# A change to a kernel

A Trainium2 kernel in raw Bass. Each change is traced through the code before it is run; then its result is given, and at the end why.

## The inputs

From the reference program:

~~~python
D_MODEL = 1024
BATCH = 1
SEQ = 256
DEPTH = 2
GMLP_GROUPS = 8
GMLP_GROUP_DIM = 64
GMLP_WIDTH = GMLP_GROUPS * GMLP_GROUP_DIM
CHUNK = 128
MLA_HEADS = 8
QK_NOPE_DIM = 64
QK_ROPE_DIM = 32
V_HEAD_DIM = 64
Q_LORA_RANK = 384
KV_LORA_RANK = 256
QK_HEAD_DIM = QK_NOPE_DIM + QK_ROPE_DIM
MLA_WIDTH = MLA_HEADS * V_HEAD_DIM
ROPE_THETA = 10000.0
Q_BLOCK = 128
IN_SPLITS = (
    GMLP_WIDTH,
    2 * GMLP_WIDTH,
    2 * GMLP_WIDTH + Q_LORA_RANK,
    2 * GMLP_WIDTH + Q_LORA_RANK + KV_LORA_RANK,
    2 * GMLP_WIDTH + Q_LORA_RANK + KV_LORA_RANK + QK_ROPE_DIM,
    2 * GMLP_WIDTH + Q_LORA_RANK + KV_LORA_RANK + QK_ROPE_DIM + D_MODEL,
)
IN_TOTAL = 2 * GMLP_WIDTH + Q_LORA_RANK + KV_LORA_RANK + QK_ROPE_DIM + 2 * D_MODEL
DENSE_FF = 2752
N_EXPERTS = 8
TOP_K = 2
EXPERT_FF = 3584
MOE_BLOCK = 128
N_DENSE = (DEPTH + 1) // 2
N_MOE = DEPTH // 2
EPS = 1e-6
kernel_name = "hybrid_gmlp_mla_moe_block"
_drawn_inputs = setup_inputs
def setup_inputs(seed: int = 0) -> dict:
    key = jax.random.key(seed)
    ks = iter(jax.random.split(key, 32))
    L, D = DEPTH, D_MODEL
    def nrm(shape, scale):
        return jax.random.normal(next(ks), shape, jnp.float32) * scale
    return {
        "x": nrm((BATCH, SEQ, D), 1.0),
        "c": nrm((BATCH, D), 1.0),
        "positions": jnp.broadcast_to(jnp.arange(SEQ, dtype=jnp.int32)[None, :], (BATCH, SEQ)),
        "ada_w": nrm((L, D, 6 * D), D ** -0.5),
        "ada_b": nrm((L, 6 * D), 0.02),
        "norm_mix_pre": 1.0 + nrm((L, D), 0.05),
        "norm_mix_post": 1.0 + nrm((L, D), 0.05),
        "norm_ffn_pre": 1.0 + nrm((L, D), 0.05),
        "norm_ffn_post": 1.0 + nrm((L, D), 0.05),
        "w_in": nrm((L, D, IN_TOTAL), D ** -0.5),
        "gmlp_ln_g": 1.0 + nrm((L, GMLP_WIDTH), 0.05),
        "gmlp_ln_b": nrm((L, GMLP_WIDTH), 0.02),
        "gmlp_ws": nrm((L, GMLP_GROUPS, CHUNK, CHUNK), CHUNK ** -0.5),
        "gmlp_bs": 1.0 + nrm((L, GMLP_GROUPS, CHUNK), 0.02),
        "mla_q_norm": 1.0 + nrm((L, Q_LORA_RANK), 0.05),
        "mla_w_uq": nrm((L, Q_LORA_RANK, MLA_HEADS * QK_HEAD_DIM), Q_LORA_RANK ** -0.5),
        "mla_kv_norm": 1.0 + nrm((L, KV_LORA_RANK), 0.05),
        "mla_w_ukv": nrm((L, KV_LORA_RANK, MLA_HEADS * (QK_NOPE_DIM + V_HEAD_DIM)), KV_LORA_RANK ** -0.5),
        "w_branch_a": nrm((L, GMLP_WIDTH, D), GMLP_WIDTH ** -0.5),
        "w_branch_b": nrm((L, MLA_WIDTH, D), MLA_WIDTH ** -0.5),
        "w_out": nrm((L, D, D), D ** -0.5),
        "ffn_w_gate": nrm((N_DENSE, D, DENSE_FF), D ** -0.5),
        "ffn_w_up": nrm((N_DENSE, D, DENSE_FF), D ** -0.5),
        "ffn_w_down": nrm((N_DENSE, DENSE_FF, D), DENSE_FF ** -0.5),
        "moe_router": nrm((N_MOE, D, N_EXPERTS), D ** -0.5),
        "moe_router_bias": nrm((N_MOE, N_EXPERTS), 0.01),
        "moe_w1": nrm((N_MOE, N_EXPERTS, D, EXPERT_FF), D ** -0.5),
        "moe_w3": nrm((N_MOE, N_EXPERTS, D, EXPERT_FF), D ** -0.5),
        "moe_w2": nrm((N_MOE, N_EXPERTS, EXPERT_FF, D), EXPERT_FF ** -0.5),
    }
def setup_inputs(seed=0):
    import zlib
    import numpy as np
    out = dict(_drawn_inputs(seed))
    spreads = {}
    factors = {'mla_q_norm': 5.888, 'gmlp_ln_b': 2.67}
    for name, (base, spread) in spreads.items():
        noise = np.random.default_rng([zlib.crc32(name.encode()), seed]).standard_normal(out[name].shape)
        drawn = base * np.exp(spread * noise) if base else spread * noise
        out[name] = __import__('jax').numpy.asarray(drawn.astype(out[name].dtype))
    for name, factor in factors.items():
        out[name] = (out[name] * factor).astype(out[name].dtype)
    return out
~~~

## The kernel

This version passes the check below. Parts that the changes do not touch are left out, as marked.

~~~python
from contextlib import ExitStack
import numpy as np
import concourse.bass as bass
from concourse import mybir
P = 128
D = 1024
SEQ = 256
T = SEQ // P
K = D // P
L = 2
GROUPS, GDIM = 8, 64
GW = GROUPS * GDIM
HEADS, NOPE, ROPE, VD = 8, 64, 32, 64
# ... lines 14 to 20 left out
FF_SIZES = (512, 384, 320, 512, 512, 512)
# ... lines 22 to 28 left out
EXPERTS = 8
FF_EXP = 3584
GRP = 512
NG = FF_EXP // GRP
SPARE = 3
# ... lines 34 to 45 left out
i32 = mybir.dt.int32
ALU = mybir.AluOpType
ACT = mybir.ActivationFunctionType
AX = mybir.AxisListType.X
# ... lines 50 to 83 left out
        at = FF_SIZES[:j].count(w)
        for kind in ("fg", "fu"):
# ... lines 86 to 89 left out
WEIGHTS = mixer_chunks(0) + ffn_chunks() + mixer_chunks(1)
CHUNK = {name: s for s, (name, _, _, _) in enumerate(WEIGHTS)}
NW = len(WEIGHTS)
# ... lines 93 to 102 left out
        for a, (_, _, at) in enumerate(ADA_AT):
# ... lines 104 to 129 left out
def spot(kind, g, half=1):
# ... lines 131 to 135 left out
def item_order():
    out = []
    for g in range(NG):
        out += [(spot(kind, g, h), kind, g, h) for kind in ("w1", "w3") for h in range(2)]
        if g:
            out += [(spot("w2", g - 1, h), "w2", g - 1, h) for h in range(2)]
# ... lines 142 to 151 stand in the diff
        small = n in SMALL_AT
        item, g = divmod(at[small], NG)
        out.append((LARGE + item if small else item, g))
        at[small] += 1
    return out
# ... lines 157 to 170 stand in the diff
GATHERED = {i: sum((o >= LARGE) == (i >= LARGE) for o in PREPS[1:p + 1]) for p, i in enumerate(PREPS)}
FINISHED = {i: f + 1 for f, i in enumerate(FINISH)}
# ... lines 173 to 179 stand in the diff
    kin = [o for o in order[:j] if (o >= LARGE) == (i >= LARGE)]
    return kin[-1] if kin else None
def unit_chunk(n, kind, half):
    if kind == "w2":
        n += 1
    return max(6 * n - 2, 0) + {"w1": 0, "w3": 2, "w2": 4 if n < UNITS_ALL else 0}[kind] + half
# ... lines 186 to 189 left out
X_BANK = (1, 3)
CQ_BANK, KR_BANK, V_BANK, U_BANK = (0, 5), (1, 6), (2, 3), (4, 7)
FG_BANK, FU_BANK = (0, 1), (2, 7)
R_BANK = (0, 5)
# ... lines 194 to 200 left out
def build(nc, A, out):
    with ExitStack() as ctx:
        def sb(name, shape, dt=f32):
            return ctx.enter_context(nc.sbuf_tensor(name, shape, dt))
        def sem(name):
            return ctx.enter_context(nc.semaphore(name))
# ... lines 207 to 212 left out
        r4 = sb("r4", [P, 4 * 512])
        r5 = sb("r5", [P, T * HEADS * VD])
        r6 = sb("r6", [P, 2 * HEADS * SEQ])
        r7 = sb("r7", [P, D])
        gate_m = sb("gate_m", [P, D])
        cbc = sb("c_rows", [P, D])
        hTh, hTl = (sb(n, [P, K, SEQ], f32r) for n in ("hT_hi", "hT_lo"))
        bTh, bTl = (sb(n, [P, K, SEQ], f32r) for n in ("bT_hi", "bT_lo"))
# ... lines 221 to 224 left out
        ones = sb("ones", [P, P])
        before = sb("before", [P, P])
        mask = sb("mask", [P, 2 * P])
        slots, slots1 = sb("slots", [P, P]), sb("slots_from_1", [P, P])
# ... lines 229 to 233 left out
        small = sb("small", [P, 4])
# ... lines 235 to 238 left out
        lt_mask = sb("lt_mask", [P, EXPERTS, EXPERTS])
        spare_no = sb("spare_no", [P, SPARE, EXPERTS])
        eidx = sb("expert_idx", [P, EXPERTS])
        pos_tab, gate_tab = (sb(n, [P, T, ITEMS]) for n in ("pos_tab", "gate_tab"))
        pg = sb("pg", [P, T])
# ... lines 244 to 253 stand in the diff
        msy, msx = (sb(n, [P, T, 2]) for n in ("mean_sq_y", "mean_sq_x"))
        ps = ctx.enter_context(nc.psum_tensor("ps", [P, 8, 512], f32))
# ... lines 256 to 267 left out
        S = r4[:, :].rearrange("p (u s) -> p u s", u=4)
# ... lines 269 to 274 left out
        y_exp = r6[:, 0:T * D].rearrange("p (t d) -> p t d", t=T)
# ... lines 276 to 286 left out
        tok_i = r4[:, P + EXPERTS:P + EXPERTS + T].bitcast(i32)
        ang = r4[:, 2 * P:2 * P + T * HALF].rearrange("p (t d) -> p t d", t=T)
        hs = [(r2 if g == NG - 1 else r3)[:, at:at + GRP] for g in range(NG)
              for at in [0 if g == NG - 1 else 1024 + GRP * (g % 2)]]
        h_large = r3[:, 1024:1024 + GRP]
        gate_s, up_s = r2[:, 0:GRP], r2[:, GRP:2 * GRP]
        h_small = r2[:, 1024:1280].rearrange("p (c s) -> p c s", c=4)
# ... lines 294 to 299 stand in the diff
        def x_pair(i):
            if i >= LARGE:
                both = (bTh, bTl)[(i - LARGE) % 2]
                return both[:, :, P:P + HALF_CAP], both[:, :, P + HALF_CAP:2 * P]
            at = slice((i % 2) * P, (i % 2 + 1) * P)
# ... lines 305 to 328 left out
        def col(at, n=1):
# ... lines 330 to 341 left out
        used = sem("used")
# ... lines 343 to 362 left out
        router_full, ex_in, ex_done, sel_ready, count_full, pos_ready, gates_ready, route_ready = (
            sem(n) for n in ("router_full", "ex_in", "ex_done", "sel_ready", "count_full", "pos_ready", "gates_ready",
                             "route_ready"))
        m_pos, m_gath, m_xf, m_xh, m_x = (sem(n) for n in ("m_pos", "m_gath", "m_xf", "m_xh", "m_x"))
        m_gt, m_gtc, m_silu, m_hb, m_t, m_hh, m_h = (sem(n) for n in ("m_gt", "m_gtc", "m_silu", "m_hb", "m_t", "m_hh", "m_h"))
        m_yc, m_sc, m_acc, m_y0 = sem("m_yc"), sem("m_sc"), sem("m_acc"), sem("m_y0")
        xn_ready, xn_out, y_zero = sem("xn_ready"), sem("xn_out"), sem("y_zero")
        first_hot, idx_full, idx_ready = sem("first_hot"), sem("idx_full"), sem("idx_ready")
        xr_full, xr_act, xr_dve = sem("xr_full"), sem("xr_act"), sem("xr_dve")
        bw_ready, bw_full, ov_ready, hot0_ready, x0_act = (sem(n) for n in ("bw_ready", "bw_full", "ov_ready", "hot0_ready", "x0_act"))
# ... lines 373 to 379 stand in the diff
        v_step, v_loop, v_rows = sem("v_step"), sem("v_loop"), sem("v_rows")
        p_step = sem("p_step")
        block = ctx.enter_context(nc.Block())
        @block.sync
        def _(sp):
            sp.dma_start(c_row, A["c"]).then_inc(c_in, 16)
            for t in range(T):
                sp.dma_start(x[:, t, :], A["x"][0, t * P:(t + 1) * P, :]).then_inc(x_in[t], 16)
            def slot_free(r):
                slot, fill, before_ = RING[r]
# ... lines 390 to 396 stand in the diff
                _, t, (a, b), _ = WEIGHTS[s]
                sp.dma_start(early[s], A[t][a, b]).then_inc(early_in[s], 16)
            def first_pair(kk, arrived):
                for s in range(2):
                    _, t, (a, b), e = WEIGHTS[s]
                    at = slice(kk * e // 2, (kk + 1) * e // 2)
                    sp.dma_start(early[s][:, at], A[t][a, b][:, at]).then_inc(arrived[s], 16)
            for r, (kind, n, q) in enumerate(STREAM):
                slot_free(r)
                if kind == "first" and q < 2:
                    sp.dma_start(raw[:, q, 0:D], A["w_first"][q, :, 0:D]).then_inc(half_in[q], 16)
                    sp.dma_start(raw[:, q, D:CH], A["w_first"][q, :, D:CH]).then_inc(raw_full[q], 16)
                    if q == 0:
                        sp.dma_start(cols[:, :], A["cols"]).then_inc(consts_in, 16)
# ... lines 411 to 420 left out
                sp.dma_start(raw_of(r, e), src).then_inc(raw_full[RING[r][0]], 16)
                if kind == "first":
                    early_load(q)
            def moe_load(r, kind, e, g, half):
# ... lines 425 to 428 left out
                sp.dma_start(raw_of(r), src).then_inc(raw_full[RING[r][0]], 16)
# ... lines 430 to 438 left out
            for n, (i, g) in enumerate(UNITS):
                if g == 0:
                    sp.wait_ge(experts_ready, 1)
# ... lines 442 to 461 left out
        def _(pool):
            def load_ws(l):
                pool.dma_start(r7[:, :], A["ws"][l]).then_inc(ws_in, 16)
            def load_ln(l):
                pool.dma_start(ln_g, A["ln_g"][l:l + 1].to_broadcast([P, GW])).then_inc(ln_in, 16)
                pool.dma_start(ln_b, A["ln_b"][l:l + 1].to_broadcast([P, GW])).then_inc(ln_in, 16)
            def spread_gate(g, dst, s):
# ... lines 469 to 471 left out
                pool.dma_start(dst[:, :], gate_rows[g:g + 1].rearrange("o p k -> o (p k)").to_broadcast([P, D])).then_inc(s, 16)
# ... lines 473 to 478 left out
            pool.memset(ones[:, :], 1.0).then_inc(p_step, 1)
            pool.memset(before[:, :], 1.0).then_inc(p_step, 1)
            pool.memset(mask[:, :], 0.0).then_inc(p_step, 1)
            pool.memset(lt_mask[:, :, :], 1.0).then_inc(p_step, 1)
            for j in range(SPARE):
                pool.memset(spare_no[:, j, :], float(j)).then_inc(p_step, 1)
# ... lines 485 to 489 left out
            pool.iota(tok_i, pattern=[[P, T]], base=0, channel_multiplier=1).then_inc(p_step, 1)
            pool.memset(vals[:, :, :], 1.0).then_inc(p_step, 1)
# ... lines 492 to 501 left out
            pool.tensor_copy(slots[:, :], slots_i).then_inc(pool_setup, 1)
            pool.tensor_scalar(slots1[:, :], slots_i, 1.0, None, ALU.add).then_inc(pool_setup, 1)
            pool.tensor_copy(eidx[:, :], eidx_i).then_inc(pool_setup, 1)
            def link(ins):
                steps[0] += 1
                ins.then_inc(p_step, 1)
                pool.wait_ge(p_step, steps[0])
# ... lines 509 to 511 left out
            C2 = float(np.round((TWO_PI - C1) * 2 ** 20) / 2 ** 20)
            C3 = float(TWO_PI - C1 - C2)
# ... lines 514 to 521 stand in the diff
                m = pool.tensor_scalar(ang[:, t, :], inv[:, :], posf[:, t:t + 1], None, ALU.mult)
            link(m)
# ... lines 524 to 536 left out
            pool.wait_ge(used, CHUNK["m0.ck3"] + 1)
# ... lines 538 to 549 left out
            pool.wait_ge(z_full, 2 * T)
            spread_gate(3, gate_f, gate_f_in)
# ... lines 552 to 558 stand in the diff
            pool.tensor_copy(slots_s[:, HALF_CAP:P], slots[:, 0:HALF_CAP]).then_inc(small_ready, 1)
            pool.tensor_tensor(stack, ident[:, 0:HALF_CAP], ident[:, HALF_CAP:P], ALU.add).then_inc(small_ready, 1)
            pool.wait_ge(xn_out, 16)
            def gather_rows(i):
                p, before_ = PREP_OF[i], same_kind_before(PREPS[1:], i)
                pool.wait_ge(idx_ready, p + 1)
                if before_ is not None:
# ... lines 566 to 588 stand in the diff
        def _(act):
            done = [PLAIN]
            def hi_part(s):
# ... lines 592 to 594 left out
                if s >= PLAIN + NHIGH:
                    act.wait_ge(used, s - NHIGH + 1)
                act.activation(high_of(s, e), raw_of(r, e), ACT.Copy).then_inc(hi_done, 1)
# ... lines 598 to 601 left out
            def need(name):
                act.wait_ge(used, CHUNK[name] + 1)
            def moe_hi(*chunks):
                for c in chunks:
                    r, s = NR + c, NW + c
                    wait_full(act, r)
                    act.wait_ge(used, s - NHIGH + 1)
                    act.activation(high_of(s), raw_of(r), ACT.Copy).then_inc(hi_done, 1)
# ... lines 610 to 625 left out
            def square_half(src, half, acc):
                act.activation(scratch_m[:, half, :], src, ACT.Square, scale=D ** -0.5, accum_out=acc[:, half:half + 1]).then_inc(sq_done, 1)
# ... lines 628 to 683 left out
            def mixer(l):
# ... lines 685 to 698 left out
                for t in range(T):
                    bank = KR_BANK[t]
# ... lines 701 to 794 left out
            def ffn():
                def hidden_rows_hi(j):
                    slots = 4 * (j % 2), (FF_SIZES[j] + P - 1) // P
# ... lines 798 to 848 left out
            def rows_scaled(i, h):
                p, small, before_ = PREP_OF[i], i >= LARGE, same_kind_before(PREPS, i)
# ... lines 851 to 859 left out
            def rows_hi(i, h):
# ... lines 861 to 865 left out
                act.activation(x_pair(i)[0][:, k, :], x_staged[i >= LARGE][:, k, :], ACT.Copy).then_inc(m_xh, 1)
            def hidden_hi(n):
                act.wait_ge(m_t, n + 1)
                act.activation(bTh[:, large_slots(n), 0:P], ps[:, 2, :].rearrange("p (c s) -> p c s", c=4), ACT.Copy).then_inc(m_hh, 1)
            def small_silu(n):
                act.wait_ge(m_t, n + 1)
                act.activation(h_small, ps[:, 2, 0:256].rearrange("p (c s) -> p c s", c=4), ACT.Silu).then_inc(m_st, 1)
            def small_hi(n):
                act.wait_ge(m_sm, N_SMALL[n + 1])
                act.activation(h_both[:, :, 0:HALF_CAP], h_small, ACT.Copy).then_inc(m_hh, 1)
            def weighted_y(i):
                small, before_ = i >= LARGE, same_kind_before(FINISH, i)
                act.wait_ge(used, NW + unit_chunk(FINAL[i], "w2", 1) + 1)
                if before_ is not None:
                    act.wait_ge(rows_out, ROWS_OUT[before_])
                if small and i + 1 < EXPERTS:
                    act.wait_ge(m_gath, 2 * PREP_OF[i + 1] + 2)
                bank = 6 if small else 4
                act.activation(y_rows[small].rearrange("p (c s) -> p c s", c=2), ps[:, bank:bank + 2, :], ACT.Identity,
                               scale=held[:, i, 2:3]).then_inc(m_yc, 1)
            def up_done(n, kind):
                act.wait_ge(used, NW + unit_chunk(n, kind, 1) + 1)
            def unit(n):
# ... lines 889 to 902 left out
                after = b + 6 if n else 4
                up_done(n, "w1")
                if SMALL[n]:
                    act.activation(gate_s, ps[:, 0, :], ACT.Copy).then_inc(m_silu, 1)
                else:
                    act.activation(h_large, ps[:, 0, :], ACT.Silu).then_inc(m_silu, 1)
                if n and SMALL[n - 1]:
                    small_hi(n - 1)
                if (i, g) == (END, 3):
                    act.wait_ge(m_gt, 1)
# ... lines 913 to 926 stand in the diff
                act.activation(hTh[:, 4 * h:4 * h + 4, 0:P],
                               r3[:, 512 * h:512 * h + 512].rearrange("p (k s) -> p k s", k=4), ACT.Copy).then_inc(m_xh, 1)
            def spare_hidden_hi(i, g):
                act.wait_ge(m_t, i * NG + g + 1)
                act.activation(bTh[:, hslots(g), 0:P], ps[:, 6, :].rearrange("p (c s) -> p c s", c=4), ACT.Copy).then_inc(m_hh, 1)
            def spare_item(i):
# ... lines 933 to 939 left out
                for g in range(NG):
                    c = spot("w1", g)
                    upto_c(min(c + 2, PER_ITEM - 1))
                    act.wait_ge(used, i * PER_ITEM + (NW + c + 1))
# ... lines 944 to 946 left out
                    if g == 3:
                        act.wait_ge(m_gt, i - (EXPERTS - 2))
                        act.activation(r4[:, 512:512 + SEQ], ps[:, 7, 0:SEQ], ACT.Copy).then_inc(m_gtc, 1)
                upto_c(PER_ITEM - 2)
                spare_hidden_hi(i, NG - 1)
# ... lines 952 to 963 stand in the diff
            for h in range(2):
                first_scaled(h)
                for b in (2 * h, 2 * h + 1):
                    first_high(b)
                moe_hi(h)
# ... lines 969 to 991 left out
        def _(dve):
            steps = [0]
            def link(ins):
                steps[0] += 1
                ins.then_inc(v_step, 1)
                dve.wait_ge(v_step, steps[0])
# ... lines 998 to 1183 left out
            def mixer(l):
# ... lines 1185 to 1296 left out
                for j in range(4):
# ... lines 1298 to 1302 left out
                    for m_ in range(2):
# ... lines 1304 to 1306 left out
                        dve.tensor_tensor(merged[:, mm, :], sg[:, 0:SEQ], sg[:, SEQ:2 * SEQ], ALU.add).then_inc(mg_done, 1)
# ... lines 1308 to 1311 left out
            def ffn():
                def hidden_rows_lo(j):
                    slots = 4 * (j % 2), (FF_SIZES[j] + P - 1) // P
                    for t in range(T):
                        dve.wait_ge(hbh_ready, T * j + t + 1)
                        at = slice(slots[0], slots[0] + slots[1]), slice(t * P, (t + 1) * P)
                        dve.tensor_tensor(bTl[:, at[0], at[1]], ps[:, FU_BANK[t], 0:slots[1] * P].rearrange("p (c s) -> p c s", c=slots[1]),
                                          bTh[:, at[0], at[1]].bitcast(f32), ALU.subtract).then_inc(hb_ready, 1)
                for j, w in enumerate(FF_SIZES):
# ... lines 1321 to 1324 left out
                    for t in range(T):
                        dve.wait_ge(silu_done, T * j + t + 1)
                        dve.wait_ge(used, CHUNK[f"fu{j}b"] + 1)
# ... lines 1328 to 1335 left out
            E = EXPERTS
            at = [0]
            def tile(*shape):
                n = int(np.prod(shape))
                v = r4[:, 1024 + at[0]:1024 + at[0] + n]
                at[0] += n
                return v.rearrange("p (a b) -> p a b", a=shape[0]) if len(shape) == 2 else (
                    v.rearrange("p (a b c) -> p a b c", a=shape[0], b=shape[1]) if len(shape) == 3 else v)
            ex, sel, lg, rank = tile(T, E), tile(T, E), tile(T, E), tile(T, E)
# ... lines 1345 to 1347 left out
            cmp, eq = tile(T, E, E), tile(T, E, E)
            ov, orank, ee, one, which, w3 = tile(E), tile(E), tile(E, E), tile(SPARE, E), tile(SPARE, E), tile(T, SPARE, E)
# ... lines 1350 to 1355 stand in the diff
            dve.tensor_tensor(wra, wr, AB[:, 3, 0, :].unsqueeze(2).to_broadcast([P, K, E]), ALU.mult)
            dve.reduce_sum(bw, wrb.rearrange("p k e -> p e k"), AX).then_inc(bw_ready, 1)
            def top_two(t):
                dve.wait_ge(router_full, t + 1)
                link(dve.scalar_tensor_tensor(lg[:, t, :], ps[:, R_BANK[t], 0:E], rstd[:, T + t:T + t + 1], base, ALU.mult, ALU.add))
                other = lg[:, t, :].unsqueeze(1).to_broadcast([P, E, E])
                own = lg[:, t, :].unsqueeze(2).to_broadcast([P, E, E])
                dve.tensor_tensor(cmp[:, t], other, own, ALU.is_gt)
                link(dve.tensor_tensor(eq[:, t], other, own, ALU.is_equal))
                link(dve.tensor_tensor(eq[:, t], eq[:, t], lt_mask[:, :, :], ALU.mult))
                link(dve.tensor_tensor(cmp[:, t], cmp[:, t], eq[:, t], ALU.add))
                link(dve.reduce_sum(rank[:, t, :], cmp[:, t], AX))
# ... lines 1368 to 1385 stand in the diff
                link(dve.tensor_tensor(ee, perm, eidx[:, :].unsqueeze(1).to_broadcast([P, E, E]), ALU.mult))
# ... lines 1387 to 1392 stand in the diff
                link(m)
                for t in range(T):
                    m = dve.reduce_sum(pos_tab[:, t, 0:E], cmp[:, t], AX)
                link(m)
                for t in range(T):
                    dve.tensor_scalar(r4[:, t * P:(t + 1) * P], slots1[:, :], pos_tab[:, t, 0:1], rstd[:, T + t:T + t + 1],
                                      ALU.is_equal, ALU.mult).then_inc(m_pos if t else hot0_ready, 1)
# ... lines 1400 to 1402 left out
            def raw_turned():
                dve.wait_ge(xr_full, 1)
                dve.tensor_copy(hf[:, 0:4, 0:P], ps[:, X_BANK[0], :].rearrange("p (k s) -> p k s", k=4)).then_inc(xr_dve, 1)
# ... lines 1406 to 1418 left out
            dve.wait_ge(rstd_ready, roots[0])
            dve.reciprocal(rstd[:, T + 1:T + 2], rstd[:, T + 1:T + 2]).then_inc(rs_ready, 1)
# ... lines 1421 to 1428 stand in the diff
                m = dve.tensor_scalar(ex[:, t, :], lg[:, t, :], small[:, t:t + 1], None, ALU.subtract)
            m.then_inc(ex_in, 1)
            def gates():
# ... lines 1432 to 1434 left out
                link(dve.reciprocal(small[:, T:2 * T], small[:, T:2 * T]))
                for t in range(T):
                    m = dve.tensor_scalar(gate_x[:, t, :], ex[:, t, :], small[:, T + t:T + t + 1], None, ALU.mult)
                m.then_inc(gates_ready, 1)
# ... lines 1439 to 1449 stand in the diff
                link(dve.tensor_scalar(ov, ov, HALF_CAP + 0.5, None, ALU.is_gt))
                for t in range(T):
                    m = dve.tensor_tensor(over[:, t, :], slot_x[:, t, :], capx, ALU.subtract)
# ... lines 1453 to 1466 left out
            def spare_tables():
# ... lines 1468 to 1472 left out
                link(dve.reduce_sum(gate_tab[:, :, E:ITEMS], w3, AX))
                dve.tensor_copy(info[:, E:ITEMS + 1], info_f[:, E:ITEMS + 1]).then_inc(route_ready, 1)
                dve.wait_ge(route_ready, 1)
# ... lines 1476 to 1483 stand in the diff
                dve.tensor_copy(vals[:, :, 2], gate_tab[:, :, i:i + 1].rearrange("p t o -> p (t o)")).then_inc(v_loop, 1)
# ... lines 1485 to 1497 stand in the diff
                for t in range(T):
                    one_hot(t, rstd[:, T + t:T + t + 1])
                    m = gate_hot(t)
                m.then_inc(m_pos, 1)
            def rows(i):
# ... lines 1503 to 1514 stand in the diff
                    k = 4 * h + kk
# ... lines 1516 to 1518 left out
            def first_low(b):
                dve.wait_ge(x0_high, b + 1)
                dve.tensor_tensor(hTl[:, 2 * b:2 * b + 2, 0:P], r3[:, 256 * b:256 * (b + 1)].rearrange("p (k s) -> p k s", k=2),
                                  hTh[:, 2 * b:2 * b + 2, 0:P].bitcast(f32), ALU.subtract).then_inc(x0_low, 1)
            def rows_lo(i, h):
# ... lines 1524 to 1526 left out
                dve.tensor_tensor(low[:, k, :], x_staged[i >= LARGE][:, k, :], high[:, k, :].bitcast(f32), ALU.subtract).then_inc(m_x, 1)
            def spare_x(i, h):
                dve.wait_ge(m_xh, i * 2 + h - 1)
                dve.tensor_tensor(hTl[:, 4 * h:4 * h + 4, 0:P], r3[:, 512 * h:512 * h + 512].rearrange("p (k s) -> p k s", k=4),
                                  hTh[:, 4 * h:4 * h + 4, 0:P].bitcast(f32), ALU.subtract).then_inc(m_x, 1)
            def hidden(n):
                dve.wait_ge(m_silu, n + 1)
                dve.wait_ge(used, NW + unit_chunk(n, "w3", 1) + 1)
                dve.tensor_tensor(h_large, h_large, ps[:, 1, :], ALU.mult).then_inc(m_hb, 1)
            def hidden_lo(n):
                dve.wait_ge(m_hh, n + 1)
                dve.tensor_tensor(bTl[:, large_slots(n), 0:P], ps[:, 2, :].rearrange("p (c s) -> p c s", c=4),
                                  bTh[:, large_slots(n), 0:P].bitcast(f32), ALU.subtract).then_inc(m_h, 1)
            def small_hidden(n):
                dve.wait_ge(m_st, N_SMALL[n + 1])
                dve.tensor_tensor(h_small, h_small, ps[:, 2, 256:512].rearrange("p (c s) -> p c s", c=4), ALU.mult).then_inc(m_sm, 1)
            def small_lo(n):
                dve.wait_ge(m_hh, n + 1)
                dve.tensor_tensor(h_both[:, :, HALF_CAP:P], h_small, h_both[:, :, 0:HALF_CAP].bitcast(f32), ALU.subtract).then_inc(m_h, 1)
            def spare_hidden(i, g):
                a = hs[g]
                dve.wait_ge(m_silu, i * NG + g + 1)
                dve.wait_ge(used, i * PER_ITEM + (NW + spot("w3", g) + 1))
                dve.tensor_tensor(a, a, ps[:, 2 + g % 2, :], ALU.mult).then_inc(m_hb, 1)
            def spare_hidden_lo(i, g):
                dve.wait_ge(m_hh, i * NG + g + 1)
                dve.tensor_tensor(bTl[:, hslots(g), 0:P], ps[:, 6, :].rearrange("p (c s) -> p c s", c=4),
# ... lines 1554 to 1562 stand in the diff
            TABLES = {4: overflow, 5: spare_ranks, 6: spare_experts, 7: spare_tables}
            def first_x():
                for h in range(2):
                    dve.wait_ge(m_gath, h + 1)
# ... lines 1567 to 1580 left out
            def unit(n):
                i, g = UNITS[n]
                b = max(6 * n - 2, 0)
                after = b + 6 if n else 4
# ... lines 1585 to 1587 left out
                if n:
# ... lines 1589 to 1591 left out
                    if SMALL[n - 1]:
                        small_lo(n - 1)
                if n == 0:
# ... lines 1595 to 1605 stand in the diff
                if n in TABLES:
                    TABLES[n]()
# ... lines 1608 to 1645 left out
            def last_residual(t):
                for half in range(2):
                    at = slice(half * 512, (half + 1) * 512)
                    dve.scalar_tensor_tensor(o_sb[:, t, at], y_sb[:, t, at], rstd[:, t:t + 1], x[:, t, at],
                                             ALU.mult, ALU.add).then_inc(o_done, 1)
# ... lines 1651 to 1661 stand in the diff
            link(gated(0))
            dve.wait_ge(rstd_ready, roots[0])
# ... lines 1664 to 1666 left out
            with dve.If(spare > 0):
# ... lines 1668 to 1672 left out
                dve.memset(small[:, 1:2], 0.0).then_inc(sum_ready, 1)
# ... lines 1674 to 1681 left out
        def _(pe):
# ... lines 1683 to 1690 left out
            def finish(name, m):
                m.then_inc(used, 1)
# ... lines 1693 to 1736 left out
            def keep_busy(n, bank):
                for _ in range(n):
                    pe.matmul(ps[:, bank, 0:2 * P], ident[:, :], mask[:, :], start=True, stop=True)
# ... lines 1740 to 1971 left out
            def ffn():
                def up(kind, j, half, t, first=False):
                    wh, wl = chunk(f"{kind}{j}{'ab'[half]}")
                    bank, width = (FG_BANK if kind == "fg" else FU_BANK)[t], FF_SIZES[j]
# ... lines 1976 to 2048 left out
            def count(bank, dst, tiles):
                for n, (lhs, t) in enumerate(tiles):
                    m = pe.matmul(ps[:, bank, dst:dst + EXPERTS], lhs[:, :], sel[:, t, :], start=(n == 0), stop=(n == len(tiles) - 1))
                m.then_inc(count_full, 1)
            def gather_first(t, half):
# ... lines 2054 to 2056 left out
                if t:
                    m.then_inc(m_gath, 1)
            pe.wait_ge(bw_ready, 1)
            pe.matmul(ps[:, 7, 0:EXPERTS], ones[:, :], bw, start=True, stop=True).then_inc(bw_full, 1)
# ... lines 2061 to 2068 left out
            count(0, 32, [(before, 0)])
            pe.wait_ge(xr_act, 2)
            route(1, 0)
# ... lines 2072 to 2079 stand in the diff
            pe.wait_ge(m_pos, 1)
# ... lines 2081 to 2087 stand in the diff
                    for t in range(T):
                        m = pe.matmul(ps[:, bank, kk * P:(kk + 1) * P], x[:, t, k * P:(k + 1) * P], r4[:, t * P:(t + 1) * P],
                                      start=(t == 0), stop=(t == T - 1))
                m.then_inc(m_gath, 1)
            def slot_rows(i):
# ... lines 2093 to 2095 left out
                else:
                    pe.wait_ge(m_pos, p + 1)
                    pe.wait_ge(idx_ready, p)
# ... lines 2099 to 2103 left out
            def turn_rows(i, h):
                p = PREP_OF[i]
                pe.wait_ge(rows_in[i >= LARGE], 16 * GATHERED[i])
# ... lines 2107 to 2110 left out
                m.then_inc(m_gath, 1)
# ... lines 2112 to 2120 left out
            def unit_up(n, kind):
                i, g = UNITS[n]
                xh, xl = x_pair(i)
                bank = 0 if kind == "w1" else 1
# ... lines 2125 to 2155 left out
            def unit_down(n, turn_next=False, last=False):
                i, g = UNITS[n]
                small = SMALL[n]
# ... lines 2159 to 2234 left out
            def spare_turn(i, g):
                pe.wait_ge(m_hb, N_LARGE[UNITS_ALL] + (i - EXPERTS) * NG + g + 1)
# ... lines 2237 to 2239 left out
            def spare_down(i, g, turn_next=False, last=False):
                pe.wait_ge(m_h, i * NG + g + 1)
                for half in range(2):
# ... lines 2243 to 2254 left out
                    m.then_inc(used, 1)
                    if turn_next and half == 0:
                        spare_turn(i, g + 1)
            def scatter(i, q, bank=7):
                if q and bank == 7:
                    pe.wait_ge(m_acc, (i - (EXPERTS - 1)) * 4 + q)
                m = pe.matmul(ps[:, bank, :], r4[:, 512 + (q // 2) * P:512 + (q // 2 + 1) * P], r5[:, (q % 2) * 512:(q % 2 + 1) * 512],
                              start=True, stop=True)
                m.then_inc(m_sc, 1)
            def drain(i):
                if i < EXPERTS:
                    unit_down(UNITS_ALL - 1, last=True)
                    pe.wait_ge(m_yc, EXPERTS - 1)
                else:
                    spare_down(i, NG - 1, last=True)
                pe.wait_ge(m_gtc, i - (EXPERTS - 2))
# ... lines 2271 to 2277 stand in the diff
            pe.wait_ge(route_ready, 1)
            spare = pe.value_load(info[0:1, ITEMS:ITEMS + 1], min_val=0, max_val=SPARE)
# ... lines 2280 to 2351 left out
~~~

## The check

Each version is built for the chip and then run in the instruction-level simulator with its race detector on. The run must end, and the outputs must be finite and agree with the reference within bounds. A version can fail by a data race, a semaphore race, a deadlock, NaN or inf, wrong values, a read of memory that it has not written, or a refusal by the build. The simulator fills memory that was never written with NaN and refuses most reads of bytes that still belong to an earlier tile. The race detector takes semaphore waits and drains, with what follows from them, as order. Queue order serves between TensorE's matmuls and transposes, except in the row-tile case below; on another engine it does not order a compute instruction's write after an earlier compute instruction's read, whatever the distance. It also counts as data races, when nothing orders them, two engines on one PSUM bank and 32-partition quadrant, reads included; two matmuls from different row tiles of one tiling mode into one bank and quadrant; and two Pool instructions in which different Q7 cores both read or both write the same 16 partitions, the cores being counted from each operand's start partition. A wait on an engine's compute instruction covers its earlier compute instructions. Most reads of SBUF or PSUM bytes last written under another tensor's name are refused, padding included.

## Change 1, to the kernel above

~~~diff
--- before.py
+++ after.py
@@ -142,10 +142,12 @@
     return out
 LAST = [(PER_ITEM - 2 + h, "w2", NG - 1, h) for h in range(2)]
 DRAIN = (7, 0, 1, 2)
+END_DRAIN = (4, 0, 1, 2)
 LARGE = 4
 HALF_CAP = P // 2
+K_TOP = 2
 UNITS_ALL = EXPERTS * NG
-SMALL_AT = [4 + (7 * k + 3) // 4 for k in range((EXPERTS - LARGE) * NG)]
+SMALL_AT = [5 + 2 * k if k < 22 else 28 + k for k in range((EXPERTS - LARGE) * NG)]
 def units():
     out, at = [], [0, 0]
     for n in range(UNITS_ALL):
@@ -157,14 +159,14 @@
 UNITS = units()
 FIRST = {i: UNITS.index((i, 0)) for i in range(EXPERTS)}
 FINAL = {i: UNITS.index((i, NG - 1)) for i in range(EXPERTS)}
-END = LARGE - 1
+END = EXPERTS - 1
 SMALL = [i >= LARGE for i, _ in UNITS]
 N_LARGE = [SMALL[:n].count(False) for n in range(UNITS_ALL + 1)]
 N_SMALL = [SMALL[:n].count(True) for n in range(UNITS_ALL + 1)]
-PREPS = (0, 4, 1, 5, 2, 6, 7, 3)
+PREPS = (0, 4, 1, 5, 2, 6, 3, 7)
 PREP_OF = {i: p for p, i in enumerate(PREPS)}
-PREP_AT = {4: (0, 1, 2, 3), 1: (6, 7, 9, 10), 5: (11, 12, 14, 15), 2: (19, 20, 22, 23), 6: (23, 24, 26, 27),
-           7: (35, 36, 38, 39), 3: (39, 40, 41, 42)}
+PREP_AT = {4: (1, 2, 3, 4), 1: (5, 6, 8, 9), 5: (13, 14, 16, 17), 2: (18, 19, 22, 23), 6: (27, 28, 30, 31),
+           3: (32, 33, 36, 37), 7: (40, 41, 44, 45)}
 SELECT_AT, ROWS_AT = ({at[z]: i for i, at in PREP_AT.items()} for z in range(2))
 TURN_AT = {at[2 + h]: (i, h) for i, at in PREP_AT.items() for h in range(2)}
 FINISH = sorted((i for i in range(EXPERTS) if i != END), key=FINAL.get)
@@ -173,7 +175,7 @@
 FINISH_AT = {FINAL[i] + 2: i for i in FINISH}
 ROWS_OUT = {}
 for _i in FINISH:
-    ROWS_OUT[_i] = max(ROWS_OUT.values(), default=16) + (32 if _i >= LARGE else 16)
+    ROWS_OUT[_i] = max(ROWS_OUT.values(), default=16 * K_TOP) + (32 if _i >= LARGE else 16)
 ALL_ROWS = max(ROWS_OUT.values())
 def same_kind_before(order, i):
     j = order.index(i)
@@ -244,10 +246,10 @@
         vals = sb("slot_vals", [P, T, 4])
         held = sb("slot_held", [P, EXPERTS, 4])
         dump, ndump = sb("dump_row", [P, 1]), sb("neg_dump_row", [P, 1])
-        gidx, sidx = (sb(n, [P, EXPERTS], i32) for n in ("gather_row", "scatter_row"))
+        sidx, yidx = (sb(n, [P, EXPERTS], i32) for n in ("token_row", "choice_row"))
         srow = sb("scatter_row_f", [P, 1])
         rows_x = nc.dram_tensor("rows_x", [SEQ, D], f32, kind="Internal").ap()
-        rows_y = nc.dram_tensor("rows_y", [SEQ + P, D], f32, kind="Internal").ap()
+        rows_y = nc.dram_tensor("rows_y", [K_TOP * SEQ + P, D], f32, kind="Internal").ap()
         gate_rows = nc.dram_tensor("gate_rows", [len(GATES), P, K], f32, kind="Internal").ap()
         info = sb("info", [P, ITEMS + 1], i32)
         gv = sb("ada_gate", [P, len(GATES), K])
@@ -294,6 +296,7 @@
         stack = r2[:, 1280:1280 + HALF_CAP]
         slots_s = r2[:, 1344:1344 + P]
         x_rows_of = {False: cbc, True: gate_m}
+        y_second = (cbc, gate_m)
         x_staged = {False: r3[:, 0:K * P].rearrange("p (k s) -> p k s", k=K),
                     True: r3[:, 1536:1536 + K * HALF_CAP].rearrange("p (k s) -> p k s", k=K)}
         y_rows = {False: r5[:, :], True: gate_m[:, :]}
@@ -373,7 +376,7 @@
         x0_dve, x0_high, x0_low = sem("x0_dve"), sem("x0_high"), sem("x0_low")
         ym_done, xh_done, hf_dve, hbt_full, rs_ready = (sem(n) for n in ("ym_done", "xh_done", "hf_dve", "hbt_full", "rs_ready"))
         rows_in = {False: sem("rows_in_large"), True: sem("rows_in_small")}
-        rows_out, y_in = sem("rows_out"), sem("y_in")
+        rows_out, y_in, y_whole = sem("rows_out"), sem("y_in"), sem("y_whole")
         m_up, m_st, m_sm = sem("m_up"), sem("m_st"), sem("m_sm")
         small_ready, experts_ready = sem("small_ready"), sem("experts_ready")
         o_done, out_done = sem("o_done"), sem("out_done")
@@ -390,7 +393,7 @@
                 if before_ is not None:
                     sp.wait_ge(raw_done, before_ + 1)
                 elif slot == NRAW:
-                    sp.wait_ge(rows_out, 16)
+                    sp.wait_ge(rows_out, 16 * K_TOP)
                 elif slot == NRAW + 1:
                     sp.wait_ge(xn_out, 16)
             def early_load(s):
@@ -514,8 +517,8 @@
             BIG = 1.5 * 2.0 ** 23
             LIMIT = float(np.nextafter(np.float32(np.pi), np.float32(0)))
             pool.tensor_copy(vals[:, :, 0], tok_i)
-            pool.tensor_scalar(dump[:, :], tok_i[:, 0:1], float(SEQ), None, ALU.add)
-            pool.tensor_scalar(ndump[:, :], tok_i[:, 0:1], -1.0, -float(SEQ), ALU.mult, ALU.add)
+            pool.tensor_scalar(dump[:, :], tok_i[:, 0:1], float(K_TOP * SEQ), None, ALU.add)
+            pool.tensor_scalar(ndump[:, :], tok_i[:, 0:1], -1.0, -float(K_TOP * SEQ), ALU.mult, ALU.add)
             pool.wait_ge(consts_in, 16)
             link(pool.tensor_copy(posf[:, :], col(COL_AT, T).bitcast(i32)))
             for t in range(T):
@@ -552,7 +555,8 @@
             pool.wait_ge(mt_ready, 2 * T)
             pool.memset(r6[:, 0:T * D], 0.0).then_inc(y_zero, 1)
             pool.wait_ge(y_zero, 1)
-            pool.dma_start(rows_y[0:SEQ].rearrange("(t p) d -> p t d", p=P), y_exp).then_inc(rows_out, 16)
+            for c in range(K_TOP):
+                pool.dma_start(rows_y[c * SEQ:(c + 1) * SEQ].rearrange("(t p) d -> p t d", p=P), y_exp).then_inc(rows_out, 16)
             pool.wait_ge(xn_ready, 1)
             pool.dma_start(rows_x.rearrange("(t p) d -> p t d", p=P), xn).then_inc(xn_out, 16)
             pool.tensor_copy(slots_s[:, 0:HALF_CAP], slots[:, 0:HALF_CAP]).then_inc(small_ready, 1)
@@ -566,23 +570,31 @@
                     pool.wait_ge(m_gath, 2 * PREP_OF[before_] + 2)
                 if i >= LARGE and i > LARGE + 1:
                     pool.wait_ge(rows_out, ROWS_OUT[before_ - 1])
-                pool.indirect_dma_start(out=x_rows_of[i >= LARGE][:, :], out_offset=None, in_=rows_x,
-                                        in_offset=bass.IndirectOffsetOnAxis(ap=gidx[:, i:i + 1], axis=0)).then_inc(rows_in[i >= LARGE], 16)
+                rows_each = P if i < LARGE else HALF_CAP
+                pool.indirect_dma_start(out=x_rows_of[i >= LARGE][0:rows_each, :], out_offset=None, in_=rows_x,
+                                        in_offset=bass.IndirectOffsetOnAxis(ap=sidx[0:rows_each, i:i + 1], axis=0),
+                                        bounds_check=SEQ - 1, oob_is_err=False).then_inc(rows_in[i >= LARGE], 16)
             def scatter_rows(i):
                 f = FINISHED[i]
                 pool.wait_ge(m_yc, f)
                 rows_each = P if i < LARGE else HALF_CAP
-                halves = [slice(at, at + rows_each) for at in range(0, P, rows_each)]
-                for h, at in enumerate(halves):
-                    pool.wait_ge(rows_out, ROWS_OUT[i] - 16 * (len(halves) - h))
-                    pool.indirect_dma_start(out=rows_y, out_offset=bass.IndirectOffsetOnAxis(ap=sidx[0:rows_each, i:i + 1], axis=0),
-                                            in_=y_rows[i >= LARGE][at, :], in_offset=None, compute_op=ALU.add).then_inc(rows_out, 16)
+                pool.wait_ge(rows_out, ROWS_OUT[i] - (16 if i < LARGE else 32))
+                pool.indirect_dma_start(out=rows_y, out_offset=bass.IndirectOffsetOnAxis(ap=yidx[0:rows_each, i:i + 1], axis=0),
+                                        in_=y_rows[i >= LARGE][0:rows_each, :], in_offset=None,
+                                        bounds_check=K_TOP * SEQ - 1, oob_is_err=False).then_inc(rows_out, 16)
+                if i >= LARGE:
+                    pool.wait_ge(rows_out, ROWS_OUT[i] - 16)
+                    pool.indirect_dma_start(out=rows_y, out_offset=bass.IndirectOffsetOnAxis(ap=yidx[0:HALF_CAP, i:i + 1], axis=0),
+                                            in_=y_rows[True][HALF_CAP:P, :], in_offset=None, compute_op=ALU.add).then_inc(rows_out, 16)
             for n in range(UNITS_ALL):
                 if n in ROWS_AT:
                     gather_rows(ROWS_AT[n])
                 if n in FINISH_AT:
                     scatter_rows(FINISH_AT[n])
             pool.wait_ge(rows_out, ALL_ROWS)
+            pool.wait_ge(m_gath, 2 * EXPERTS)
+            for t in range(T):
+                pool.dma_start(y_second[t][:, :], rows_y[SEQ + t * P:SEQ + (t + 1) * P]).then_inc(y_in, 16)
             pool.wait_ge(raw_done, LAST_IN[NRAW] + 1)
             pool.dma_start(y_exp, rows_y[0:SEQ].rearrange("(t p) d -> p t d", p=P)).then_inc(y_in, 16)
         @block.scalar
@@ -913,14 +925,18 @@
                     act.activation(r4[:, 512:512 + SEQ], ps[:, 3, 0:SEQ], ACT.Copy).then_inc(m_gtc, 1)
                 if n in TURN_AT:
                     rows_scaled(*TURN_AT[n])
-                moe_hi(after)
+                if n < UNITS_ALL - 1:
+                    moe_hi(after)
                 if SMALL[n]:
                     up_done(n, "w3")
                     act.activation(up_s, ps[:, 1, :], ACT.Copy).then_inc(m_up, 1)
                 if n in TURN_AT:
                     rows_hi(*TURN_AT[n])
                 if n == UNITS_ALL - 1:
-                    hidden_hi(n)
+                    moe_hi(after)
+                    small_silu(n)
+                    act.wait_ge(used, NW + unit_chunk(n - 1, "w2", 1) + 1)
+                    small_hi(n)
                 moe_hi(after + 1)
             def spare_x(i, h):
                 act.wait_ge(m_xf, i * 2 + h - 1)
@@ -952,12 +968,14 @@
                 upto_c(PER_ITEM - 1)
                 act.activation(warm[:, :], warm[:, :], ACT.Sqrt)
             def drain(i):
+                bank = 4
                 if i < EXPERTS:
-                    act.wait_ge(rows_out, ROWS_OUT[same_kind_before(FINISH + [END], END)])
+                    act.wait_ge(rows_out, ALL_ROWS)
+                    bank = 6
                 act.wait_ge(m_y0, i - (EXPERTS - 2))
-                act.activation(r5[:, 0:512], ps[:, 4, :], ACT.Copy).then_inc(m_yc, 1)
+                act.activation(r5[:, 0:512], ps[:, bank, :], ACT.Copy).then_inc(m_yc, 1)
                 act.wait_ge(used, i * PER_ITEM + (NW + PER_ITEM))
-                act.activation(r5[:, 512:1024], ps[:, 5, :], ACT.Copy).then_inc(m_yc, 1)
+                act.activation(r5[:, 512:1024], ps[:, bank + 1, :], ACT.Copy).then_inc(m_yc, 1)
             def y_half(q):
                 act.activation(scratch[:, q // 2, (q % 2) * 512:(q % 2 + 1) * 512], y_exp[:, q // 2, (q % 2) * 512:(q % 2 + 1) * 512],
                                ACT.Square, scale=D ** -0.5, accum_out=ms[:, q:q + 1]).then_inc(sq_done, 1)
@@ -1350,6 +1368,7 @@
             info_f = tile(ITEMS + 1)
             slot_x, gate_x, over = tile(T, E), tile(T, E), tile(T, E)
             cnt, order, capx, perm = tile(E), tile(E), tile(E), tile(E, E)
+            which_choice, choice_tab = tile(T, E, E), tile(T, E)
             wr = col(COL_WR, K * E).rearrange("p (k e) -> p k e", k=K)
             link(dve.tensor_tensor(wrb, wr, AB[:, 3, 1, :].unsqueeze(2).to_broadcast([P, K, E]), ALU.mult))
             dve.memset(r4[:, 1024 + 4 * T * E + 2 * K * E:1024 + 4 * T * E + 3 * K * E], 0.0)
@@ -1368,18 +1387,13 @@
                 dve.tensor_scalar(sel[:, t, :], rank[:, t, :], 1.5, None, ALU.is_lt).then_inc(sel_ready, 1)
                 dve.wait_ge(sel_ready, t + 1)
             def first_slots(t):
-                dve.wait_ge(count_full, t + 1)
+                dve.wait_ge(count_full, 2 * t + 1)
                 link(dve.scalar_tensor_tensor(slot_x[:, t, :], ps[:, 0, 32 + t * E:32 + (t + 1) * E], 1.0, sel[:, t, :], ALU.add, ALU.mult))
             def expert_order():
-                dve.wait_ge(count_full, T + 1)
-                dve.tensor_copy(cnt, ps[:, R_BANK[1], 32:32 + E]).then_inc(ov_ready, 1)
-                dve.wait_ge(ov_ready, 1)
-                other = cnt.unsqueeze(1).to_broadcast([P, E, E])
-                own = cnt.unsqueeze(2).to_broadcast([P, E, E])
-                dve.tensor_tensor(cmp[:, 0], other, own, ALU.is_gt)
-                link(dve.tensor_tensor(eq[:, 0], other, own, ALU.is_equal))
-                link(dve.tensor_tensor(eq[:, 0], eq[:, 0], lt_mask[:, :, :], ALU.mult))
-                link(dve.tensor_tensor(cmp[:, 0], cmp[:, 0], eq[:, 0], ALU.add))
+                dve.wait_ge(count_full, 2)
+                link(dve.scalar_tensor_tensor(orank, ps[:, R_BANK[1], 32:32 + E], float(E), eidx[:, :], ALU.mult, ALU.subtract))
+                link(dve.tensor_tensor(cmp[:, 0], orank.unsqueeze(1).to_broadcast([P, E, E]), orank.unsqueeze(2).to_broadcast([P, E, E]),
+                                       ALU.is_gt))
                 link(dve.reduce_sum(order, cmp[:, 0], AX))
                 link(dve.tensor_tensor(perm, order.unsqueeze(1).to_broadcast([P, E, E]),
                                        eidx[:, :].unsqueeze(2).to_broadcast([P, E, E]), ALU.is_equal))
@@ -1387,6 +1401,8 @@
                 link(dve.reduce_sum(info_f[:, 0:E], ee, AX))
                 dve.tensor_copy(info[:, 0:E], info_f[:, 0:E]).then_inc(experts_ready, 1)
                 dve.wait_ge(experts_ready, 1)
+                dve.tensor_copy(cnt, ps[:, R_BANK[1], 32:32 + E]).then_inc(ov_ready, 1)
+                dve.wait_ge(ov_ready, 1)
             def item_slots():
                 for t in range(T):
                     m = dve.tensor_tensor(cmp[:, t], perm, slot_x[:, t, :].unsqueeze(1).to_broadcast([P, E, E]), ALU.mult)
@@ -1421,8 +1437,8 @@
             dve.wait_ge(rs_ready, 1)
             first_slots(0)
             top_two(1)
+            expert_order()
             first_slots(1)
-            expert_order()
             item_slots()
             link(dve.reduce_max(small[:, 0:T], lg, AX))
             for t in range(T):
@@ -1439,11 +1455,14 @@
                 dve.wait_ge(gates_ready, 1)
             def item_gates():
                 for t in range(T):
+                    dve.tensor_tensor(which_choice[:, t], perm, rank[:, t, :].unsqueeze(1).to_broadcast([P, E, E]), ALU.mult)
                     m = dve.tensor_tensor(eq[:, t], perm, gate_x[:, t, :].unsqueeze(1).to_broadcast([P, E, E]), ALU.mult)
                 link(m)
                 for t in range(T):
+                    dve.reduce_sum(choice_tab[:, t, :], which_choice[:, t], AX)
                     m = dve.reduce_sum(gate_tab[:, t, 0:E], eq[:, t], AX)
                 link(m)
+                dve.tensor_scalar(vals[:, :, 3], choice_tab[:, :, 0], float(SEQ), None, ALU.mult)
             def overflow():
                 link(dve.tensor_scalar(capx, order, LARGE - 0.5, float(HALF_CAP), ALU.is_lt, ALU.mult))
                 link(dve.tensor_tensor(ov, cnt, capx, ALU.subtract))
@@ -1476,8 +1495,8 @@
             def one_hot(t, value, small=False):
                 return dve.tensor_scalar(r4[:, t * P:(t + 1) * P], (slots_s if small else slots)[:, :], pg[:, t:t + 1], value,
                                          ALU.is_equal, ALU.mult)
-            def gate_hot(t):
-                return dve.tensor_scalar(r4[:, 256 + t * P:256 + (t + 1) * P], slots[:, :], pg[:, t:t + 1], vals[:, t, 2:3],
+            def gate_hot(t, small=False):
+                return dve.tensor_scalar(r4[:, 256 + t * P:256 + (t + 1) * P], (slots_s if small else slots)[:, :], pg[:, t:t + 1], vals[:, t, 2:3],
                                          ALU.is_equal, ALU.mult)
             def picked(i, p):
                 dve.tensor_copy(pg[:, :], pos_tab[:, :, i:i + 1].rearrange("p t o -> p (t o)"))
@@ -1485,13 +1504,14 @@
                 dve.wait_ge(v_loop, p + 1)
             def select(i):
                 p = PREP_OF[i]
+                dve.tensor_scalar(vals[:, :, 3], choice_tab[:, :, i], float(SEQ), None, ALU.mult)
                 picked(i, p)
                 if i >= LARGE:
                     dve.wait_ge(small_ready, 3)
                 for t in range(T):
                     m = one_hot(t, 1.0, i >= LARGE)
                     if i == END:
-                        m = gate_hot(t)
+                        m = gate_hot(t, True)
                 m.then_inc(m_pos, 1)
             def spare_select(i):
                 picked(i, i)
@@ -1503,12 +1523,12 @@
                 p = PREP_OF[i]
                 bank = 7 if p < 2 else 3
                 dve.wait_ge(idx_full, p + 1)
-                dve.tensor_copy(gidx[:, i:i + 1], ps[:, bank, 0:1])
                 dve.tensor_copy(held[:, i, :], ps[:, bank, 0:4]).then_inc(v_rows, 1)
                 dve.wait_ge(v_rows, 2 * p + 1)
                 dve.scalar_tensor_tensor(srow[:, :], held[:, i, 1:2], ndump[:, :], held[:, i, 0:1], ALU.mult, ALU.add).then_inc(v_rows, 1)
                 dve.wait_ge(v_rows, 2 * p + 2)
-                dve.tensor_scalar(sidx[:, i:i + 1], srow[:, :], dump[:, :], None, ALU.add).then_inc(idx_ready, 1)
+                dve.tensor_scalar(sidx[:, i:i + 1], srow[:, :], dump[:, :], None, ALU.add)
+                dve.tensor_scalar(yidx[:, i:i + 1], srow[:, :], dump[:, :], held[:, i, 3:4], ALU.add, ALU.add).then_inc(idx_ready, 1)
             def spare_gathered(i, h):
                 dve.wait_ge(m_gath, i * 2 + h + 1)
                 for kk in range(4):
@@ -1554,9 +1574,7 @@
                                   bTh[:, hslots(g), 0:P].bitcast(f32), ALU.subtract).then_inc(m_h, 1)
             def add_y(i, q, bank=7):
                 ya = y_exp[:, q // 2, (q % 2) * 512:(q % 2 + 1) * 512]
-                if q == 0 and i < EXPERTS:
-                    dve.wait_ge(y_in, 16)
-                elif q == 0:
+                if q == 0 and i >= EXPERTS:
                     dve.wait_ge(m_acc, (i - (EXPERTS - 1)) * 4)
                 dve.wait_ge(m_sc, (i - (EXPERTS - 1)) * 4 + q + 1)
                 dve.tensor_tensor(ya, ya, ps[:, bank, :], ALU.add).then_inc(m_acc, 1)
@@ -1595,11 +1613,10 @@
                     rows(0)
                 if n in ROWS_AT:
                     rows(ROWS_AT[n])
-                if n == UNITS_ALL - 1:
-                    hidden(n)
                 moe_lo(after)
                 if n == UNITS_ALL - 1:
-                    hidden_lo(n)
+                    small_hidden(n)
+                    small_lo(n)
                 elif not SMALL[n]:
                     hidden(n)
                 moe_lo(after + 1)
@@ -1651,11 +1668,15 @@
             first_x()
             for n in range(UNITS_ALL):
                 unit(n)
+            dve.wait_ge(y_in, 16 * (T + 1))
+            for t in range(T):
+                dve.tensor_tensor(y_exp[:, t, :], y_exp[:, t, :], y_second[t][:, :], ALU.add).then_inc(y_whole, 1)
+            dve.wait_ge(y_whole, T)
             dve.wait_ge(gate_f_in, 16 * L)
             for q in range(3):
-                add_y(EXPERTS - 1, q, DRAIN[q])
+                add_y(EXPERTS - 1, q, END_DRAIN[q])
             y_inverse(0)
-            add_y(EXPERTS - 1, 3, DRAIN[3])
+            add_y(EXPERTS - 1, 3, END_DRAIN[3])
             dve.wait_ge(m_acc, 4)
             gated(1)
             y_inverse(1)
@@ -2072,8 +2093,8 @@
             pe.wait_ge(xr_act, 3)
             route(1, 1)
             pe.wait_ge(sel_ready, 2)
+            count(R_BANK[1], 32, [(ones, 0), (ones, 1)])
             count(0, 40, [(ones, 0), (before, 1)])
-            count(R_BANK[1], 32, [(ones, 0), (ones, 1)])
             keep_busy(10, X_BANK[1])
             pe.wait_ge(hot0_ready, 1)
             gather_first(0, 0)
@@ -2081,7 +2102,7 @@
             gather_first(1, 0)
             gather_first(0, 1)
             gather_first(1, 1)
-            keep_busy(4, X_BANK[1])
+            keep_busy(9, X_BANK[1])
             def gather(i, part, bank=7):
                 for kk in range(4):
                     k = 4 * part + kk
@@ -2271,7 +2292,7 @@
                 for q in range(4):
                     if q < 2:
                         pe.wait_ge(m_yc, i * 2 - (EXPERTS - 1) + q + 1)
-                    scatter(i, q, DRAIN[q])
+                    scatter(i, q, (END_DRAIN if i < EXPERTS else DRAIN)[q])
             for n in range(UNITS_ALL):
                 unit(n)
             drain(EXPERTS - 1)
~~~

### Trace

**Step 1. Inventory, in diff order.**
- Constants: `END_DRAIN`, `K_TOP = 2`, a new `SMALL_AT`, `END = 7`, and new `PREPS`, `PREP_AT`.
- `ROWS_OUT` starts from 32.
- `gidx` is replaced by `yidx`, and `rows_y` grows to 640 rows.
- `y_second = (cbc, gate_m)`, plus a semaphore `y_whole`.
- SP waits for `rows_out` 32. Pool's dump rows start at 512, and two DMAs zero `rows_y`.
- Gathers use `sidx` with a bounds check. Scatters use `yidx`: a plain write, then an add for the second half of small items. Two loads of choice-1 rows follow.
- ACT: the last unit is small, and the drain reads banks 6, 7.
- DVE: new tiles, reordered counts, an `orank` key, `vals[:, :, 3]`, a small `gate_hot`, a new `rows`, a changed last unit, and the y sum.
- PE: the counts are swapped, `keep_busy(9)`, and the drain banks change.

**Step 2. Schedule by hand.** For k<22, `SMALL_AT` gives 5,7,…,47; then 50..55: 28 entries. Large units are 0..4, the even numbers 6..46, and 48,49: also 28. FIRST: 0→0, 4→5, 1→10, 5→19, 2→24, 6→33, 3→38, 7→47. FINAL: 0→8, 4→17, 1→22, 5→31, 2→36, 6→45, 3→49, 7→55. Turns come at (3,4), (8,9), (16,17), (22,23), (30,31), (36,37), (44,45). Each precedes its FIRST, and they follow the order of `PREPS`. Item 6 reuses item 4's x half at 30, after 17. Item 7 reuses item 5's at 44, after 31. Item 3 reuses item 1's at 36, after 22.

**Step 3. `rows_out` counts.** FINISH is 0,4,1,5,2,6,3, and `ROWS_OUT` is 48,80,96,128,144,176,192. Item 0 waits for 48-16 = 32, both zeroing DMAs in full. Item 4 waits for 48, writes, waits for 64, then adds. Item 3 waits for 176. The last scatter is at unit 51, within 56. The Trainium skill warns about a partial count shared by DMAs in flight; every wait here is for the full sum issued so far. SP reuses r6 only after 32, so both reads of `y_exp` have landed.

**Step 4. Are scatter rows unique, since the plain write replaces the add?** `held` columns are token, 1, gate, choice*256. Filled: `srow = tok - dump`, so `sidx = tok` and `yidx = tok + 256*choice`. Selected experts have rank 0 or 1, so each (token, choice) belongs to one item. Unfilled: both are 512+p, above 511 and above 255, so the gather and the plain write skip it. Overflowed tokens leave zeros for the spare items to add into. For filled slots the add touches only rows written just before it, behind a wait. Unique indices hold within each DMA.

**Step 5. Do skipped gather rows leave unwritten bytes?** Small items gather into `gate_m[0:64]`; `gate_m` has been a [P, D] gate spread and later holds x or y, all finite. Large item 1 goes into `cbc`, allocated as "c_rows" [P, D]. Its earlier writers are left out; name and shape suggest a broadcast over all partitions. Finite stale rows meet gate 0 and their output row is skipped by the plain write, or added into a dump row from 512 on. An unwritten `cbc` would be a fault, but no printed line shows one.

**Step 6. Reuse of `gate_m`.** The gather of 6 (n=28) waits for `rows_out` 80, item 4's output. The gather of 7 (n=41) waits for 128, item 5's. `weighted_y(4)`, `(5)`, `(6)` wait for `m_gath` 8, 12, 16, the turn of the next small item. `y_second` loads wait for 192 and `m_gath` 16: every x turn and every scatter is over. That closes both buffers.

**Step 7. Choice column.** `item_gates` computes `perm*rank` and reduces it after `link`; the second `link` covers `choice_tab`. The `vals` write for item 0 has no increment. The following `picked` with p = 0 (its call is left out) increments `v_loop`, and a wait on an engine's compute instruction covers its earlier compute instructions. `select` rewrites column 3 before `picked`. PE's previous read of `vals` ended before `idx_full`, which the previous `rows` awaited: `rows(0)` at n=0 before select at 1, and `rows` at 2 before select at 5. `rank` is a tile of its own.

**Step 8. Tile space in r4.** There are 1024 columns. Four 16s make 64; three K*E blocks, by the memset bounds, 192; `cmp`, `eq` 256; `ov`, `orank` 16; `ee` 64; `one`, `which` 48; `w3` 48; `info_f` 12; three 16s 48; `cnt`, `order`, `capx` 24; `perm` 64. Sum 836. The new tiles add 128+16, giving 980. `base` and `bw` may add 16. Whatever else the three left-out lines hold has about 28 columns; the exact total cannot be formed.

**Step 9. Reordered counts.** PE gives 1 for bank 0, 2 for bank 5, 3 for bank 0. DVE waits for 1, 2, 3 (`2 * t + 1`). `first_slots(0)` has left bank 0 before `sel_ready` 2, so PE's `count(0, 40…)` meets no reader while DVE reads bank 5. The key `8*count - index` is distinct and breaks ties toward the lower index, as `lt_mask` did. `cmp[:, 0]` was last read under a `link`. `cnt` is read from bank 5 before `hot0_ready`, which PE awaits before it goes on.

**Step 10. `rows`.** `yidx` uses two fp32 pointer scalars, of one dtype as the skill requires. The uncounted `sidx` write precedes `idx_ready` on `yidx`, so Pool's wait covers it. The next `srow` write follows `idx_full`, whose PE instruction awaited `idx_ready`.

**Step 11. Last unit, n=55.** `after` is 334, and `unit_chunk(55,"w2",0)` is 6*56-2 = 334. ACT: copy up, high of 334, `small_silu`, wait for unit 54's w2, `small_hi`, high of 335. DVE: low of 334, `small_hidden`, `small_lo`, low of 335. Neither awaits a later instruction of the other. Overwriting `h_both` is guarded by the added `used` wait on 54. Can `small_silu(55)` overtake reads of `h_small`? The turn for 55, by the shape of `turn_next`, follows PE's `m_h` wait for 54, hence both readers. Consecutive small units 50..55 are no new form: the old formula had 10, 11.

**Step 12. Drain.** The small END holds y in banks 6,7 with high and low halves on 128 rows. `gate_hot(t, True)` repeats the gate for both halves, so the matmul sums them. ACT copies into r5 after `ALL_ROWS`. PE waits for `m_yc` 8, then 9. Bank 4 is free because `m_yc >= 7` covers item 3's read; bank 7 is avoided while ACT reads it. Banks 0,1,2 were read before `m_h` of 55. The m_y0 increment in a small last `unit_down`, and the gate transpose at (7,3), are in left-out lines; their absence would hang, and nothing printed shows it. Later spare writes to bank 4 follow DVE's `m_h`.

**Step 13. Final sum.** DVE waits for `y_in` 48, three full DMAs, adds, then waits for `y_whole` 2 before `add_y`. The removed `y_in` 16 wait is subsumed.

**Step 14. Weighing.** No printed line yields a fault. The riskiest new access is the skipped-row gather into `cbc`, then its reuse by `y_second`; the latter is closed by `pool.wait_ge(m_gath, 2 * EXPERTS)` after `ALL_ROWS`. Residual risk sits in tile space, the earlier fill of `cbc`, and `m_y0` on the small path. The forecast is a pass.

Verdict before the run: it passes the check (chance of passing: 78 in 100).

### Result

The version passed the check. It also gave the right result on a Trainium2 chip.

## Why change 1 passed

A near version failed with a data race:

~~~text
RaceCondition: Single-core race (core 0)
WRITE(bT_hi) without proper synchronization with prior op READ(bT_hi) which is PE instruction #6787, but this WRITE is only synchronized with PE instructions through #6783.
Prior Instruction I-16058 :  PE Matmult out=[dt.float32@ps_set+3584:[[4096, 128], [1, 512]]] in=[dt.float32r@lo_set+512:[[8192, 128], [1, 512]], dt.float32r@bT_hi_set+1536:[[2048, 128], [1, 128]]] start_tensor_calc=False stop_tensor_calc=False tile_size=(128, 128) tile_position=(0, 0) 
[cut]
~~~

From that version to this one:

~~~diff
--- before.py
+++ after.py
@@ -936,4 +936,5 @@
                     moe_hi(after)
                     small_silu(n)
+                    act.wait_ge(used, NW + unit_chunk(n - 1, "w2", 1) + 1)
                     small_hi(n)
                 moe_hi(after + 1)
~~~

The weakest place is the end of unit 55. Earlier small units run `small_hi(n - 1)` inside the next unit, after `up_done(n, "w1")`. Unit 55 has no successor, so its `small_hi(n)` follows `small_silu(n)` directly and overwrites `h_both[:, :, 0:HALF_CAP]`, which the message places in `bT_hi`.

The line that keeps it right is `act.wait_ge(used, NW + unit_chunk(n - 1, "w2", 1) + 1)`. With n = 55 it names chunk 328 + 4 + 1 = 333, the second w2 half of unit 54. ACT therefore writes only after PE's last down matmul of that unit has read the buffer.

Without it, the waits left before the write include `up_done(n, "w3")`, chunk 331, `m_t` in `small_silu` and `m_sm` in `small_hi`. The near version's run shows they are not enough: the write was ordered only through PE #6783, while #6787 still read `bT_hi`. That matmul's output starts at `+3584`, which is 7 * 512, bank 7, likely the second half of unit 54's down product. `turn_next and half == 0` in `spare_down` suggests the turn behind `m_t` is issued between the halves; the small branch of `unit_down` is left out.

The deciding rule, from the check and the message, is that a write on another engine needs a wait covering the earlier read.

The trace in hindsight. The forecast was right. One sentence of step 3 is too wide: "every wait here is for the full sum issued so far" holds for the waits in `scatter_rows`, but the gathers of items 6 and 7 wait for 80 and 128 when 96 and 144 have been issued. This is harmless, because each scatter DMA is issued only after all earlier ones have landed. Step 11 decided it: it named the `used` wait on unit 54 as the guard of `h_both`, which the near run confirms. The recounted numbers hold: chunk 334 for `after`, `ROWS_OUT` up to 192, `m_yc` 8 then 9, and 980 tile columns without `base` and `bw`. Step 14 ranked the `cbc` gather above that place as riskiest; no run shows it to be so. The pass settles, for the simulator, the doubts in steps 5, 8 and 12 about the earlier fill of `cbc`, the tile space and `m_y0`. Steps 5, 7, 8, 11 and 12 rested partly on left-out lines.

To carry over. When the last trip of a pipelined loop runs a stage in its own unit instead of the next one, check which wait covered the previous unit's last reader of the buffer, and whether the waits that remain reach its final half.
